# A change to a kernel

A Trainium2 kernel in Tile for eight cores. Each change is traced through the code before it is run; then its result is given, and at the end why.

## The inputs

From the reference program:

~~~python
D_MODEL = 1024
BATCH = 1
SEQ = 1024
DEPTH = 1
D_PLE = 256
GLA_HEADS = 4
GLA_DK = 64
GLA_DV = 128
GLA_KEY = GLA_HEADS * GLA_DK
GLA_VAL = GLA_HEADS * GLA_DV
GLA_GATE_RANK = 16
GLA_GATE_NORM = 16.0
GLA_CHUNK = 64
POOL_WINDOWS = (2, 4, 8, 16)
POOL_GROUPS = len(POOL_WINDOWS)
POOL_WIDTH = D_MODEL - GLA_VAL
POOL_GC = POOL_WIDTH // POOL_GROUPS
D_MIX = GLA_VAL + POOL_WIDTH
D_IN = 2 * GLA_KEY + 2 * GLA_VAL + GLA_GATE_RANK + POOL_WIDTH
D_FF = ((8 * D_MODEL + 3 * 256 - 1) // (3 * 256)) * 256
EPS = 1e-6
kernel_name = "hybrid_gla_multiscale_pool_block"
_drawn_inputs = setup_float32
def setup_float32(seed: int = 0) -> dict:
    key = jax.random.key(0)
    ks = jax.random.split(key, 20)
    f32 = jnp.float32
    def nrm(k, shape, fan_in):
        return jax.random.normal(k, shape, f32) * (fan_in ** -0.5)
    def gain(k, shape):
        return 1.0 + 0.02 * jax.random.normal(k, shape, f32)
    return {
        "x": jax.random.normal(ks[0], (BATCH, SEQ, D_MODEL), f32),
        "p": jax.random.normal(ks[1], (DEPTH, BATCH, SEQ, D_PLE), f32),
        "ln_mix": gain(ks[2], (DEPTH, D_MODEL)),
        "w_in": nrm(ks[3], (DEPTH, D_MODEL, D_IN), D_MODEL),
        "w_gate_lr": nrm(ks[4], (DEPTH, GLA_GATE_RANK, GLA_KEY), GLA_GATE_RANK),
        "b_gate": 0.1 * jax.random.normal(ks[5], (DEPTH, GLA_KEY), f32),
        "gla_norm": gain(ks[6], (DEPTH, GLA_DV)),
        "w_pool": nrm(ks[7], (DEPTH, POOL_GROUPS, POOL_GC, POOL_GC), POOL_GC),
        "pool_scale": gain(ks[8], (DEPTH, POOL_WIDTH)),
        "w_out": nrm(ks[9], (DEPTH, D_MIX, D_MODEL), D_MIX),
        "ln_ffn": gain(ks[10], (DEPTH, D_MODEL)),
        "w_ffn_gate": nrm(ks[11], (DEPTH, D_MODEL, D_FF), D_MODEL),
        "w_ffn_up": nrm(ks[12], (DEPTH, D_MODEL, D_FF), D_MODEL),
        "w_ffn_down": nrm(ks[13], (DEPTH, D_FF, D_MODEL), D_FF),
        "ln_ple": gain(ks[14], (DEPTH, D_MODEL)),
        "w_ple_gate": nrm(ks[15], (DEPTH, D_MODEL, D_MODEL), D_MODEL),
        "w_ple_proj": nrm(ks[16], (DEPTH, D_PLE, D_MODEL), D_PLE),
        "ln_final": gain(ks[17], (D_MODEL,)),
    }
def setup_float32(seed=0):
    import zlib
    import numpy as np
    out = dict(_drawn_inputs(seed))
    spreads = {}
    factors = {'ln_mix': 3.132,
     'b_gate': 3.434,
     'gla_norm': 66.372,
     'pool_scale': 59.291,
     'ln_ffn': 13.971,
     'ln_ple': 200.0,
     'ln_final': 23.755,
     'w_ple_gate': 24.136,
     'p': 8.0,
     'w_ple_proj': 8.0}
    for name, (base, spread) in spreads.items():
        noise = np.random.default_rng([zlib.crc32(name.encode()), seed]).standard_normal(out[name].shape)
        drawn = base * np.exp(spread * noise) if base else spread * noise
        out[name] = __import__('jax').numpy.asarray(drawn.astype(out[name].dtype))
    for name, factor in factors.items():
        out[name] = (out[name] * factor).astype(out[name].dtype)
    return out
def setup_inputs():
    return {k: jnp.asarray(v).astype(jnp.bfloat16) for k, v in setup_float32(0).items()}
~~~

## The kernel

This version passes the check below.

~~~python
import ml_dtypes
import numpy as np
from concourse import bass, mybir
from concourse.libnrt import (
    PhysicalAddress,
    get_dma_mask_from_physical,
    logical_to_physical_core_id,
)
from concourse.masks import make_identity
BF = mybir.dt.bfloat16
F32 = mybir.dt.float32
ENG = mybir.EngineType
OP = mybir.AluOpType
AF = mybir.ActivationFunctionType
AX = mybir.AxisListType
SYNC = mybir.DependencyInfo(mybir.DependencyClass.Sync, mybir.DependencyReason.DATA)
ALL = ("core_a", "core_b", "hbm")
EPS = 1e-6
WINDOWS = (2, 4, 8, 16)
def input_shard_spec():
    return {
        "x": (None, ALL, None),
        "p": (None, None, ALL, None),
        "w_ffn_gate": (None, None, "hbm"),
        "w_ffn_up": (None, None, "hbm"),
        "w_ffn_down": (None, "hbm", None),
    }
def _tables():
    out = np.zeros((8, 128, 200), np.float32)
    for core in range(8):
        for r in range(8):
            for s in range(8):
                out[core, :, r * 8 + s] = float(r < s < core)
            out[core, :, 64 + r] = 0.0 if r < core else -1e6
        for g, w in enumerate(WINDOWS):
            for i in range(16):
                cnt = min(core * 128 + i + 1, w)
                out[core, :, 72 + g * 16 + i] = 1.0 / cnt
                for j in range(i - cnt + 1, 0):
                    out[core, (core - 1) * 16 + 16 + j, 136 + g * 16 + i] = 1.0 / cnt
    return out.astype(ml_dtypes.bfloat16)
def kernel(tc, ins, outs):
    with tc.manual_schedule(engines={ENG.PE, ENG.Activation, ENG.DVE, ENG.Pool, ENG.SP}):
        _body(tc, ins, outs)
def _body(tc, ins, outs):
    nc = tc.nc
    out = outs[0]
    V, A, G, T = nc.vector, nc.scalar, nc.gpsimd, nc.tensor
    with (
        tc.sbuf_pool(name="sb", bufs=1) as P,
        tc.psum_pool(name="ps", bufs=1) as PS,
    ):
        def sb(name, shape, dt=BF, tag=None):
            return P.tile(shape, dt, name=name, tag=tag or name)
        def mm(name="mm"):
            return PS.tile([128, 512], F32, name=name, tag="mm", bufs=4)
        def acc(name="acc"):
            return PS.tile([128, 512], F32, name=name, tag="acc", bufs=2)
        def tr(name="tr"):
            return PS.tile([128, 1024], BF, name=name, tag="tr", bufs=2)
        queue = []
        def load(dst, src, eng=None, in_flight=1300000, after=None):
            i = (eng or nc.sync).dma_start(out=dst, in_=src)
            if after is not None:
                tc.add_manual_dep(i.ins, after.ins.name, SYNC, reason="leaves the queues to an exchange")
            size = 2 * int(np.prod(dst.shape))
            total = size
            for old, old_size in reversed(queue):
                if total + old_size > in_flight:
                    tc.add_manual_dep(i.ins, old.name, SYNC, reason="few loads in flight")
                    break
                total += old_size
            if eng is None:
                queue.append((i.ins, size))
        def gain_rows(name):
            return ins[name][0].rearrange("(k p) -> k p", p=128)
        gains_a = sb("gains_a", [8, 128])
        load(gains_a[:], gain_rows("ln_mix"), eng=nc.scalar)
        A.preload_act_table_set("natural_log_exp_and_others")
        xt = sb("xt", [128, 1024])
        load(xt[:], ins["x"][0])
        bg = sb("bg", [1, 256])
        load(bg[:], ins["b_gate"][0:1, :])
        warm = sb("warm", [128, 512])
        V.memset(warm[:], 0.0)
        ident = sb("ident", [128, 128])
        make_identity(nc, ident[:])
        ident = ident[:]
        win = sb("win", [128, 8, 2064], tag="bytes_a")
        win_d = ins["w_in"][0].rearrange("(k p) n -> p k n", p=128)
        def load_win(c0, c1, pieces):
            n = 8 // pieces
            for k in range(0, 8, n):
                load(win[:, k:k + n, c0:c1], win_d[:, k:k + n, c0:c1])
        wgl = sb("wgl", [16, 256])
        load_win(1536, 1552, 1)
        load_win(256, 512, 2)
        load(wgl[:], ins["w_gate_lr"][0])
        mI, mS, mK, mQ0, mQ1 = (sb(n, [128, 128]) for n in ("mI", "mS", "mK", "mQ0", "mQ1"))
        refs = sb("refs", [128, 2], F32)
        V.memset(mI[:], 1.0)
        V.memset(mQ1[:], 0.0)
        G.affine_select(out=mI[:], in_=mI[:], pattern=[[1, 128]], compare_op=OP.is_ge, fill=0.0, base=0, channel_multiplier=-1)
        V.tensor_copy(refs[:], mI[:, 31:96:64])
        V.tensor_scalar(mS[:], mI[:], -1.0, 1.0, op0=OP.mult, op1=OP.add)
        for h in range(2):
            hs = slice(64 * h, 64 * h + 64)
            V.tensor_scalar(mK[:, hs], mI[:, hs], -1.0, refs[:, h:h + 1], op0=OP.mult, op1=OP.add)
        V.tensor_scalar(mQ0[:], mI[:], refs[:, 0:1], None, op0=OP.subtract)
        V.tensor_scalar(mQ1[:, 64:128], mI[:, 64:128], refs[:, 1:2], None, op0=OP.subtract)
        mI, mS, mK, mQ0, mQ1 = (m[:] for m in (mI, mS, mK, mQ0, mQ1))
        amask = mI
        band = sb("band", [128, 4, 128])
        ptb = sb("ptb", [128, 4, 128])
        for g, w in enumerate(WINDOWS):
            G.affine_select(out=band[:, g], in_=mI, pattern=[[-1, 128]], compare_op=OP.is_ge, fill=0.0, base=w - 1, channel_multiplier=1)
            V.scalar_tensor_tensor(ptb[:, g], in0=band[:, g], scalar=1.0 / w, in1=ident, op0=OP.mult, op1=OP.subtract)
        load_win(512, 1024, 4)
        load_win(0, 256, 2)
        pid = nc.sync.partition_id()
        pre = sb("pre", [128, 200])
        load(pre[:], nc.inline_tensor(_tables().reshape(1024, -1), name="core_tbl")[bass.ds(pid * 128, 128)])
        load_win(1552, 2064, 4)
        gains_b = sb("gains_b", [21, 128])
        for name, r0, r1_ in (("ln_ffn", 0, 8), ("ln_ple", 8, 16), ("pool_scale", 16, 20), ("gla_norm", 20, 21)):
            load(gains_b[r0:r1_, :], gain_rows(name))
        load_win(1024, 1536, 4)
        wpool = sb("wpool", [128, 4, 128])
        load(wpool[:], ins["w_pool"][0].rearrange("g c d -> c g d"))
        wout = [sb("wout%d" % k, [128, 1024], tag="bytes_b%d" % k) for k in range(8)]
        wout_d = ins["w_out"][0].rearrange("(k p) n -> p k n", p=128)
        KO = (4, 5, 6, 7, 0, 1, 2, 3)
        for n in range(2):
            for k in KO:
                load(wout[k][:, n * 512:n * 512 + 512], wout_d[:, k, n * 512:n * 512 + 512])
        wg = sb("wg", [128, 8, 1408])
        wu = sb("wu", [128, 8, 1408])
        wd = sb("wd", [128, 11, 1024], tag="bytes_a")
        wg_d = ins["w_ffn_gate"][0].rearrange("(k p) n -> p k n", p=128)
        wu_d = ins["w_ffn_up"][0].rearrange("(k p) n -> p k n", p=128)
        wd_d = ins["w_ffn_down"][0].rearrange("(k p) n -> p k n", p=128)
        pt = sb("pt", [128, 256])
        wpp = sb("wpp", [128, 2, 1024])
        wpg = sb("wpg", [128, 8, 1024])
        wpg_d = ins["w_ple_gate"][0].rearrange("(k p) n -> p k n", p=128)
        lnf = sb("lnf", [128, 1024])
        def load_ffn(blocks, after=None):
            for b in blocks:
                c0, c1 = b * 256, min(1408, b * 256 + 256)
                for h in range(2):
                    for w, w_d in ((wg, wg_d), (wu, wu_d)):
                        load(w[:, 4 * h:4 * h + 4, c0:c1], w_d[:, 4 * h:4 * h + 4, c0:c1], after=after)
                        after = None
        load_ffn(range(3))
        def load_rest(after):
            load_ffn(range(3, 6), after)
            load(pt[:], ins["p"][0, 0])
            load(wpp[:], ins["w_ple_proj"][0].rearrange("(k p) n -> p k n", p=128))
            for k in range(11):
                load(wd[:, k], wd_d[:, k])
            for k in range(4):
                load(wpg[:, k], wpg_d[:, k])
        def load_last(after):
            for k in range(4, 8):
                load(wpg[:, k], wpg_d[:, k], after=after if k == 4 else None)
            load(lnf[:], ins["ln_final"][:].partition_broadcast(128))
        nhalf = sb("nhalf", [128, 8], F32)
        G.memset(nhalf[:], -0.5)
        def rstd(ms, ms2, name, cols=1, eps=EPS):
            r = sb(name, [128, cols], F32)
            G.tensor_scalar(r[:], ms, eps if ms2 is None else ms2, None if ms2 is None else eps, op0=OP.add,
                            op1=OP.bypass if ms2 is None else OP.add)
            G.tensor_tensor(r[:], r[:], nhalf[:, 0:cols], op=OP.pow)
            return r
        def transposes(ps, src, n, k0=0):
            for k in range(k0, k0 + n):
                T.transpose(ps[:, (k - k0) * 128:(k - k0 + 1) * 128], src[:, k * 128:(k + 1) * 128], ident)
        def fill(ps, n):
            for i in range(n):
                T.matmul(ps[:], lhsT=warm[:, 0:128], rhs=warm[:], start=True, stop=True)
        def evacuate_v(dst, ps, gain):
            V.tensor_tensor(dst, ps[:, 0:512].rearrange("p (k t) -> p k t", k=4),
                            gain.unsqueeze(2).to_broadcast([128, 4, 128]), op=OP.mult)
        def evacuate_a(dst, ps, gain):
            for k in range(4):
                A.activation(dst[:, k], ps[:, k * 128:k * 128 + 128], AF.Copy, scale=gain[:, k:k + 1])
        blast_all = sb("blast_all", [128, 8, 2], F32)
        st_all = sb("st_all", [128, 8, 256])
        ut_all = sb("ut_all", [128, 512])
        f_recv = [sb("f_recv%d" % i, [128, 512 + 2 * i]) for i in range(2)]
        d_recv = sb("d_recv", [128, 1024])
        with tc.collective(
            replica_groups=[list(range(8))],
            shared_outs=[t[:] for t in (blast_all, st_all, ut_all, *f_recv, d_recv)],
            sems=6,
        ) as cc:
            s_bl, s_st, s_ut, s_f0, s_f1, s_d = cc.sems
            def to_partner(dst, src, sem):
                for arm in tc.SwitchCoreId([ENG.Pool], n=128):
                    d = arm.pa.phys ^ 1
                    pa = PhysicalAddress.from_phys(d)
                    cc.remote_dma_fused([bass.RemoteDMATransfer(
                        dma_engine_mask=get_dma_mask_from_physical(arm.pa.phys, d), srcs=[src],
                        dsts=[bass.Dst(dst, rid=pa.rid, pnc=pa.pnc, write_sem=sem.sem)])])
                cc.wait_inc(sem, 16, acquire=[dst])
            wps = mm("wps")
            fill(wps, 5)
            gps = tr("gps")
            T.transpose(gps[:, 0:8], gains_a[:], ident[0:8, 0:8])
            gn_a = sb("gn_a", [128, 8], F32)
            V.tensor_copy(gn_a[:], gps[:, 0:8])
            sq = sb("sq", [128, 1024])
            ss1 = sb("ss1", [128, 1], F32)
            xps = [tr("xps") for i in range(2)]
            xT = sb("xT", [128, 8, 128])
            for i in range(2):
                transposes(xps[i], xt, 4, 4 * i)
            evacuate_v(xT[:, 0:4], xps[0], gn_a[:, 0:4])
            evacuate_a(xT[:, 4:8], xps[1], gn_a[:, 4:8])
            fill(wps, 2)
            T.matmul(wps[:, 0:256], lhsT=mI[0:1, :], rhs=bg[:], start=True, stop=True)
            bias = sb("bias", [128, 256], F32)
            A.copy(bias[:], wps[:, 0:256])
            V.scalar_tensor_tensor(sq[:], in0=xt[:], scalar=1.0 / 1024, in1=xt[:], op0=OP.mult, op1=OP.mult, accum_out=ss1[:])
            r1 = rstd(ss1[:], None, "r1")
            r1q = sb("r1q", [128, 1], F32)
            G.tensor_scalar(r1q[:], r1[:], 0.125, None, op0=OP.mult)
            def project(ps, c0, c1, ks=range(8)):
                for k in ks:
                    T.matmul(ps, lhsT=xT[:, k], rhs=win[:, k, c0:c1], start=k == 0, stop=k == 7)
            ps = mm("glr_ps")
            for k in range(8):
                T.matmul(ps[0:16, 0:128], lhsT=win[:, k, 1536:1552], rhs=xT[:, k], start=k == 0, stop=k == 7)
            glr = sb("glr", [16, 128])
            V.tensor_copy(glr[:], ps[0:16, 0:128])
            kps = acc("kps")
            project(kps[:, 0:256], 256, 512, range(4))
            ps = mm("lg_ps")
            T.matmul(ps[:, 0:256], lhsT=glr[:], rhs=wgl[:], start=True, stop=True)
            project(kps[:, 0:256], 256, 512, range(4, 8))
            lg = sb("lg", [128, 256], F32)
            V.scalar_tensor_tensor(lg[:], in0=ps[:, 0:256], scalar=r1[:], in1=bias[:], op0=OP.mult, op1=OP.add)
            la = sb("la", [128, 256], F32)
            A.activation(la[:], lg[:], AF.Abs)
            A.activation(la[:], la[:], AF.Exp, scale=-1.0)
            A.activation(la[:], la[:], AF.Ln, bias=1.0)
            gk = sb("gk", [128, 256])
            V.scalar_tensor_tensor(gk[:], in0=lg[:], scalar=0.0, in1=la[:], op0=OP.min, op1=OP.subtract)
            vps = acc("vps")
            project(vps[:], 512, 1024, range(6))
            ones = sb("ones", [128, 1])
            G.memset(ones[:], 1.0)
            cks = mm("cks")
            T.matmul(cks[:, 0:256], lhsT=mS, rhs=gk[:], start=True, stop=True)
            T.matmul(cks[:, 256:512], lhsT=mK, rhs=gk[:], start=True, stop=True)
            ci = mm("ci")
            for j in range(2):
                T.matmul(ci[:, 256 + j:257 + j], lhsT=gk[:, j * 128:(j + 1) * 128], rhs=ones[:], start=True, stop=True)
            project(vps[:], 512, 1024, (6, 7))
            cq = mm("cq")
            T.matmul(ci[:, 0:256], lhsT=mI, rhs=gk[:], start=True, stop=True)
            T.matmul(cq[:, 0:256], lhsT=mQ0, rhs=gk[:], start=True, stop=True)
            T.matmul(cq[:, 256:512], lhsT=mQ1, rhs=gk[:], start=True, stop=True)
            eks = sb("eks", [128, 512], F32)
            A.activation(eks[:, 0:256], cks[:, 0:256], AF.Exp, scale=1.0 / 16)
            blast = sb("blast", [128, 2], F32)
            V.tensor_copy(blast[:], ci[:, 256:258])
            inc = cc.remote_dma_broadcast_einops(blast_all[:], blast[:], remote_sem=s_bl, repeat="R p f -> S p R f")
            cc.wait_inc(s_bl, inc, acquire=[blast_all[:]])
            khat = sb("khat", [128, 256])
            V.scalar_tensor_tensor(khat[:], in0=kps[:, 0:256], scalar=r1[:], in1=eks[:, 0:256], op0=OP.mult, op1=OP.mult)
            v = sb("v", [128, 512])
            A.activation(v[:], vps[:], AF.Copy, scale=r1[:])
            A.activation(eks[:, 256:512], cks[:, 256:512], AF.Exp, scale=1.0 / 16)
            eq = sb("eq", [128, 768], F32)
            A.activation(eq[:, 512:768], ci[:, 0:256], AF.Exp, scale=1.0 / 16)
            A.activation(eq[:, 0:512], cq[:], AF.Exp, scale=1.0 / 16)
            sps = mm("sps")
            fill(sps, 1)
            for h in range(4):
                b = (h % 2) * 64
                T.matmul(sps[b:b + 64, (h // 2) * 128:(h // 2) * 128 + 128], lhsT=khat[:, h * 64:h * 64 + 64],
                         rhs=v[:, h * 128:h * 128 + 128], start=True, stop=True)
            st = sb("st", [128, 256])
            V.tensor_copy(st[:], sps[:, 0:256])
            inc = cc.remote_dma_broadcast_einops(st_all[:], st[:], remote_sem=s_st, repeat="R p f -> S p R f")
            cc.wait_inc(s_st, inc, acquire=[st_all[:]])
            ktil = sb("ktil", [128, 256])
            V.scalar_tensor_tensor(ktil[:], in0=kps[:, 0:256], scalar=r1[:], in1=eks[:, 256:512], op0=OP.mult, op1=OP.mult)
            qps = mm("qps")
            project(qps[:, 0:256], 0, 256)
            q3 = sb("q3", [128, 3, 256])
            for n in (2, 0, 1):
                V.scalar_tensor_tensor(q3[:, n], in0=qps[:, 0:256], scalar=r1q[:], in1=eq[:, n * 256:n * 256 + 256],
                                       op0=OP.mult, op1=OP.mult)
            ups = acc("ups")
            project(ups[:], 1552, 2064, range(4))
            qk = [tr("qk") for i in range(2)]
            srcs = (ktil[:, 0:128], ktil[:, 128:256], *(q3[:, n, j * 128:j * 128 + 128] for n in (2, 0, 1) for j in range(2)))
            qkT = sb("qkT", [128, 8, 128])
            for i in range(2):
                for n in range(4):
                    T.transpose(qk[i][:, n * 128:n * 128 + 128], srcs[4 * i + n], ident)
                A.copy(qkT[:, 4 * i:4 * i + 4], qk[i][:, 0:512].rearrange("p (n t) -> p n t", n=4))
            project(ups[:], 1552, 2064, range(4, 8))
            dsum = sb("dsum", [128, 2, 8, 8], F32)
            for j in range(2):
                V.tensor_tensor(dsum[:, j], pre[:, 0:64].rearrange("p (r s) -> p r s", r=8),
                                blast_all[:, :, j].unsqueeze(1).to_broadcast([128, 8, 8]), op=OP.mult)
            wr = sb("wr", [128, 2, 8], F32)
            V.tensor_reduce(wr[:], dsum[:], axis=AX.X, op=OP.add)
            V.tensor_tensor(wr[:], wr[:], pre[:, 64:72].unsqueeze(1).to_broadcast([128, 2, 8]), op=OP.add)
            A.activation(wr[:], wr[:], AF.Exp, scale=1.0 / 16)
            u = sb("u", [128, 512])
            A.activation(u[:], ups[:], AF.Copy, scale=r1[:])
            qw = sb("qw", [128, 2, 8, 128], tag="bytes_c")
            def weigh_v(j, r0, r1_):
                n = r1_ - r0
                V.tensor_tensor(qw[:, j, r0:r1_], qkT[:, 2 + j].unsqueeze(1).to_broadcast([128, n, 128]),
                                wr[:, j, r0:r1_].unsqueeze(2).to_broadcast([128, n, 128]), op=OP.mult)
            for r in range(5, 8):
                G.tensor_scalar(qw[:, 1, r], qkT[:, 3], wr[:, 1, r:r + 1], None, op0=OP.mult)
            for r in range(3):
                A.activation(qw[:, 1, r], qkT[:, 3], AF.Copy, scale=wr[:, 1, r:r + 1])
            weigh_v(0, 0, 8)
            at = sb("at", [128, 4, 128])
            for par in range(2):
                aps = mm("aps")
                b = par * 64
                for j in range(2):
                    T.matmul(aps[0:64, j * 128:j * 128 + 128], lhsT=qkT[b:b + 64, j, 0:64], rhs=qkT[b:b + 64, 4 + j, :], start=True, stop=True)
                    T.matmul(aps[64:128, j * 128:j * 128 + 128], lhsT=qkT[b:b + 64, j, 64:128], rhs=qkT[b:b + 64, 6 + j, :], start=True, stop=True)
                V.tensor_tensor(at[:, 2 * par:2 * par + 2, :], aps[:, 0:256].rearrange("p (j t) -> p j t", j=2),
                                amask.unsqueeze(1).to_broadcast([128, 2, 128]), op=OP.mult)
            weigh_v(1, 3, 5)
            gps = tr("gps")
            T.transpose(gps[:, 0:21], gains_b[:], ident[0:21, 0:21])
            gn = sb("gn", [128, 21], F32)
            V.tensor_copy(gn[:], gps[:, 0:21])
            inc = cc.remote_dma_broadcast_einops(ut_all[:], u[112:128, :], remote_sem=s_ut, repeat="R p f -> S (R p) f")
            cc.wait_inc(s_ut, inc, acquire=[ut_all[:]])
            edge = sb("edge", [128, 4, 16], F32)
            V.tensor_tensor(edge[:], band[:, :, 0:16], pre[:, 72:136].rearrange("p (g t) -> p g t", g=4), op=OP.mult)
            V.tensor_tensor(ptb[:, :, 0:16], edge[:], ident[:, 0:16].unsqueeze(1).to_broadcast([128, 4, 16]), op=OP.subtract)
            opss = [mm("ops") for par in range(2)]
            fill(opss[0], 1)
            gps2 = acc("gps2")
            ssq = sb("ssq", [128, 4], F32)
            ro = []
            for j in range(2):
                js = slice(j * 128, j * 128 + 128)
                project(gps2[:], 1024, 1536, (2 * j, 2 * j + 1))
                for r in range(8):
                    for par in range(2):
                        b = par * 64
                        T.matmul(opss[par][:, js], lhsT=qw[b:b + 64, j, r], rhs=st_all[b:b + 64, r, js], start=r == 0, stop=False)
                for par in range(2):
                    h = 2 * j + par
                    T.matmul(opss[par][:, js], lhsT=at[:, 2 * par + j, :], rhs=v[:, h * 128:h * 128 + 128], start=False, stop=True)
                for par in range(2):
                    h = 2 * j + par
                    A.activation(sq[:, h * 128:h * 128 + 128], opss[par][:, js], AF.Square, scale=128 ** -0.5, accum_out=ssq[:, h:h + 1])
                ro.append(rstd(ssq[:, 2 * j:2 * j + 2], None, "ro%d" % j, 2))
                if j == 0:
                    A.preload_act_table_set("silu_and_others")
            project(gps2[:], 1024, 1536, (4, 5))
            pps = mm("pps")
            for g in range(4):
                gs = slice(g * 128, g * 128 + 128)
                T.matmul(pps[:, gs], lhsT=u[:, gs], rhs=ptb[:, g], start=True, stop=False)
                T.matmul(pps[:, g * 128:g * 128 + 16], lhsT=ut_all[:, gs], rhs=pre[:, 136 + g * 16:152 + g * 16], start=False, stop=True)
            project(gps2[:], 1024, 1536, (6, 7))
            sg = sb("sg", [128, 512], F32)
            pT = sb("pT", [128, 512])
            A.copy(pT[:], pps[:])
            A.activation(sg[:, 0:256], gps2[:, 0:256], AF.Silu, scale=r1[:])
            A.activation(sg[:, 256:512], gps2[:, 256:512], AF.Silu, scale=r1[:])
            og = sb("og", [128, 4, 128])
            oh = sb("oh", [128, 256], F32)
            for h in range(2):
                V.tensor_scalar(oh[:, h * 128:h * 128 + 128], opss[h][:, 0:128], ro[0][:, h:h + 1], None, op0=OP.mult)
            V.tensor_tensor(og[:, 0:2].rearrange("p h t -> p (h t)"), oh[:], sg[:, 0:256], op=OP.mult)
            for h in (2, 3):
                V.scalar_tensor_tensor(og[:, h], in0=opss[h % 2][:, 128:256], scalar=ro[1][:, h % 2:h % 2 + 1],
                                       in1=sg[:, h * 128:h * 128 + 128], op0=OP.mult, op1=OP.mult)
            hps = [acc("hps") for n in range(2)]
            def residual(n):
                T.matmul(hps[n][:], lhsT=ident, rhs=xt[:, n * 512:n * 512 + 512], start=True, stop=False)
            residual(0)
            yps = mm("yps")
            for g in range(4):
                gs = slice(g * 128, g * 128 + 128)
                T.matmul(yps[:, gs], lhsT=wpool[:, g], rhs=pT[:, gs], start=True, stop=True)
            mixT = sb("mixT", [128, 8, 128])
            evacuate_a(mixT[:, 4:8], yps, gn[:, 16:20])
            ones2 = sb("ones2", [128, 128])
            G.memset(ones2[:], 1.0)
            h1 = sb("h1", [128, 1024], F32, tag="bytes_d")
            hb = sb("hb", [128, 1024])
            fT = [sb("fT%d" % i, [128, 512 + 2 * i]) for i in range(2)]
            fTv = [f[:, 0:512].rearrange("p (k t) -> p k t", k=4) for f in fT]
            ss2 = sb("ss2", [128, 4], F32)
            def w_out_half(n, ks, c0=0, c1=512):
                for k in ks:
                    T.matmul(hps[n][:, c0:c1], lhsT=mixT[:, k], rhs=wout[k][:, n * 512 + c0:n * 512 + c1], start=False, stop=k == 3)
            def hb_part(i):
                V.tensor_copy(hb[:, 256 * i:256 * i + 256], hps[i // 2][:, i % 2 * 256:i % 2 * 256 + 256])
            def fps_part(i):
                fps = tr("fps")
                transposes(fps, hb, 2, 2 * i)
                return fps[:, 0:256].rearrange("p (k t) -> p k t", k=2)
            def evacuate_f(i, fps):
                ks = slice(i % 2 * 2, i % 2 * 2 + 2)
                if i == 0:
                    for k in range(2):
                        A.activation(fTv[0][:, k], fps[:, k], AF.Copy, scale=gn[:, k:k + 1])
                else:
                    V.tensor_tensor(fTv[i // 2][:, ks], fps, gn[:, 2 * i:2 * i + 2].unsqueeze(2).to_broadcast([128, 2, 128]), op=OP.mult)
            ot = tr("ot")
            residual(1)
            for h in (0, 1):
                T.transpose(ot[:, h * 128:h * 128 + 128], og[:, h], ident)
            w_out_half(0, KO[0:1])
            for h in (2, 3):
                T.transpose(ot[:, h * 128:h * 128 + 128], og[:, h], ident)
            V.tensor_scalar(mixT[:, 0:4], ot[:, 0:512].rearrange("p (h t) -> p h t", h=4), gn[:, 20:21], None, op0=OP.mult)
            w_out_half(0, KO[1:4])
            w_out_half(0, KO[4:8])
            hb_part(0)
            hb_part(1)
            w_out_half(1, KO[0:2])
            evacuate_f(0, fps_part(0))
            w_out_half(1, KO[2:3])
            evacuate_f(1, fps_part(1))
            A.activation(sq[:, 0:512], hb[:, 0:512], AF.Square, scale=1.0 / 32, accum_out=ss2[:, 0:1])
            A.copy(h1[:, 0:512], hps[0][:])
            to_partner(f_recv[0][:], fT[0][:], s_f0)
            w_out_half(1, KO[3:8])
            hb_part(2)
            hb_part(3)
            for i in (2, 3):
                A.activation(sq[:, 256 * i:256 * i + 256], hb[:, 256 * i:256 * i + 256], AF.Square, scale=1.0 / 32, accum_out=ss2[:, i - 1:i])
            A.copy(h1[:, 512:1024], hps[1][:])
            G.tensor_tensor(ss2[:, 3:4], ss2[:, 0:1], ss2[:, 1:2], op=OP.add)
            r2 = rstd(ss2[:, 2:3], ss2[:, 3:4], "r2")
            def factor_row(parts, name):
                dg = sb(name + "_diag", [128, 2, 128])
                V.tensor_tensor(dg[:], ident.unsqueeze(1).to_broadcast([128, 2, 128]),
                                parts.unsqueeze(2).to_broadcast([128, 2, 128]), op=OP.mult)
                ps = PS.tile([128, 512], F32, name="row_ps", tag="tr", bufs=2)
                for i in range(2):
                    T.matmul(ps[:, 0:128], lhsT=ones2[:], rhs=dg[:, i], start=i == 0, stop=i == 1)
                row = sb(name, [128, 128], F32)
                V.tensor_copy(row[:], ps[:, 0:128])
                return row
            act = {"own": sb("act_own", [128, 11, 128]), "par": sb("act_par", [128, 11, 128])}
            fin = {"own": fTv, "par": [f[:, 0:512].rearrange("p (k t) -> p k t", k=4) for f in f_recv]}
            row = {}
            behind = []
            def gate_up_mm(who, j, ps, ks, sides=(0, 1)):
                js = slice(j * 128, j * 128 + 128)
                for side in sides:
                    w, c = ((wg, 0), (wu, 128))[side]
                    for k in ks:
                        T.matmul(ps[:, c:c + 128], lhsT=w[:, k, js], rhs=fin[who][k // 4][:, k % 4],
                                 start=k == 0 and c == 0, stop=k == 7 and c == 128)
            def finish_act():
                who, j, gu, sl = behind.pop(0)
                V.tensor_tensor(act[who][:, j], gu[:, 1], sl[:], op=OP.mult)
            def gate_up_act(who, j, ps):
                gu = P.tile([128, 2, 128], F32, name="gu_s", tag="gu_s", bufs=3)
                V.tensor_tensor(gu[:], ps[:, 0:256].rearrange("p (c t) -> p c t", c=2),
                                row[who][:].unsqueeze(1).to_broadcast([128, 2, 128]), op=OP.mult)
                sl = P.tile([128, 128], F32, name="sl", tag="sl", bufs=3)
                A.activation(sl[:], gu[:, 0], AF.Silu)
                behind.append((who, j, gu, sl))
                if len(behind) > 1:
                    finish_act()
            def gate_up(who, j):
                ps = mm("gu")
                gate_up_mm(who, j, ps, range(8))
                gate_up_act(who, j, ps)
            first = {who: [mm("gu") for j in range(2)] for who in ("own", "par")}
            gate_up_mm("own", 0, first["own"][0], range(4), (0,))
            evacuate_f(2, fps_part(2))
            gate_up_mm("own", 1, first["own"][1], range(4), (0,))
            evacuate_f(3, fps_part(3))
            for j in range(2):
                gate_up_mm("own", j, first["own"][j], range(4), (1,))
            G.tensor_copy(fT[1][:, 512:513], r2[:])
            last = G.tensor_tensor(fT[1][:, 513:514], r2[:], fT[1][:, 512:513], op=OP.subtract)
            load_rest(last)
            to_partner(f_recv[1][:], fT[1][:], s_f1)
            for j in range(2):
                gate_up_mm("par", j, first["par"][j], range(4))
            for j in range(2):
                gate_up_mm("own", j, first["own"][j], range(4, 8), (0,))
            row["own"] = factor_row(fT[1][:, 512:514], "row_own")
            for j in range(2):
                gate_up_mm("own", j, first["own"][j], range(4, 8), (1,))
                gate_up_act("own", j, first["own"][j])
            second = {"own": [acc("gu") for j in range(2)], "par": [mm("gu") for j in range(2)]}
            for side in range(2):
                for j in range(2):
                    gate_up_mm("own", 2 + j, second["own"][j], range(4), (side,))
            for j in range(2):
                gate_up_mm("par", 2 + j, second["par"][j], range(4))
            for j in range(2):
                gate_up_mm("par", j, first["par"][j], range(4, 8))
            row["par"] = factor_row(f_recv[1][:, 512:514], "row_par")
            for j in range(2):
                gate_up_act("par", j, first["par"][j])
            for who in ("own", "par"):
                for j in range(2):
                    gate_up_mm(who, 2 + j, second[who][j], range(4, 8))
                    gate_up_act(who, 2 + j, second[who][j])
            for j in range(4, 9):
                gate_up("par", j)
                gate_up("own", j)
            pp_ps = tr("pp_ps")
            transposes(pp_ps, pt, 2)
            ptT = sb("ptT", [128, 2, 128])
            V.tensor_copy(ptT[:], pp_ps[:, 0:256].rearrange("p (k t) -> p k t", k=2))
            pph = sb("pph", [128, 1024])
            def ple_proj(n):
                ps = mm("pp")
                for k in range(2):
                    T.matmul(ps[:], lhsT=ptT[:, k], rhs=wpp[:, k, n * 512:n * 512 + 512], start=k == 0, stop=k == 1)
                A.activation(pph[:, n * 512:n * 512 + 512], ps[:], AF.Copy, scale=0.5)
            for j in range(9, 11):
                gate_up("par", j)
                gate_up("own", j)
                ple_proj(j - 9)
            finish_act()
            first_sp, first_act = pid == 0, nc.scalar.partition_id() == 0
            gat = [sb("gat%d" % r, [128, 1024], tag="bytes_b%d" % r) for r in range(1, 8)]
            def down(ps, who, n, js=range(11)):
                for j in js:
                    T.matmul(ps[:], lhsT=act[who][:, j], rhs=wd[:, j, n * 512:n * 512 + 512], start=j == 0, stop=j == 10)
            d_send = sb("d_send", [128, 1024])
            dps = [acc() for n in range(2)]
            for j in range(8):
                for n in range(2):
                    down(dps[n], "par", n, (j,))
            for n in range(2):
                down(dps[n], "par", n, range(8, 11))
            A.copy(d_send[:, 0:512], dps[0][:])
            load_last(V.tensor_copy(d_send[:, 512:1024], dps[1][:]))
            to_partner(d_recv[:], d_send[:], s_d)
            dps = [acc() for n in range(2)]
            down(dps[0], "own", 0)
            h2 = sb("h2", [128, 512], F32)
            h1p = sb("h1p", [128, 512], F32)
            h2b = sb("h2b", [128, 1024])
            ss3 = sb("ss3", [128, 2], F32)
            hp = sb("hp", [128, 1024], F32, tag="bytes_c")
            eps_ = [tr("eps")]
            eT = sb("eT", [128, 8, 128])
            gple = gn[:, 8:16]
            half = [slice(n * 512, n * 512 + 512) for n in range(2)]
            for n in range(2):
                V.tensor_tensor(h1[:, half[n]], h1[:, half[n]], d_recv[:, half[n]], op=OP.add)
            G.tensor_tensor(h1p[:], h1[:, half[1]], pph[:, half[1]], op=OP.add)
            V.tensor_tensor(h2[:, half[0]], dps[0][:], h1[:, half[0]], op=OP.add)
            A.copy(h2b[:, half[0]], h2[:, half[0]])
            A.activation(sq[:, half[0]], h2[:, half[0]], AF.Square, scale=1.0 / 16, accum_out=ss3[:, 0:1])
            V.tensor_tensor(hp[:, half[0]], h2[:, half[0]], pph[:, half[0]], op=OP.add)
            down(dps[1], "own", 1, range(8))
            transposes(eps_[0], h2b, 4)
            evacuate_v(eT[:, 0:4], eps_[0], gple[:, 0:4])
            down(dps[1], "own", 1, range(8, 11))
            for i in range(2):
                V.tensor_tensor(h2b[:, 512 + 256 * i:768 + 256 * i], dps[1][:, 256 * i:256 * i + 256], h1[:, 512 + 256 * i:768 + 256 * i], op=OP.add)
            cols = [slice(0, 320), slice(320, 672), slice(672, 896), slice(896, 1024)]
            lo = [mm("lo") for c in cols]
            def logits(c, ks):
                for k in ks:
                    T.matmul(lo[c][:, 0:cols[c].stop - cols[c].start], lhsT=eT[:, k], rhs=wpg[:, k, cols[c]], start=k == 0, stop=k == 7)
            logits(0, range(4))
            logits(1, range(1))
            eps_ = [tr("eps") for i in range(2)]
            for i in range(2):
                transposes(eps_[i], h2b, 2, 4 + 2 * i)
                V.tensor_tensor(eT[:, 4 + 2 * i:6 + 2 * i], eps_[i][:, 0:256].rearrange("p (k t) -> p k t", k=2),
                                gple[:, 4 + 2 * i:6 + 2 * i].unsqueeze(2).to_broadcast([128, 2, 128]), op=OP.mult)
            V.tensor_tensor(hp[:, half[1]], dps[1][:], h1p[:], op=OP.add)
            logits(1, range(1, 4))
            A.activation(sq[:, half[1]], h2b[:, half[1]], AF.Square, scale=1.0 / 16, accum_out=ss3[:, 1:2])
            logits(0, range(4, 8))
            logits(1, range(4, 8))
            logits(2, range(8))
            logits(3, range(8))
            r3h = rstd(ss3[:, 0:1], ss3[:, 1:2], "r3h", eps=4 * EPS)
            th = sb("th", [128, 1024])
            h3 = sb("h3", [128, 1024], F32)
            ss4 = sb("ss4", [128, 5], F32)
            G.memset(ss4[:, 4:5], EPS)
            def tanh(c):
                A.activation(th[:, cols[c]], lo[c][:, 0:cols[c].stop - cols[c].start], AF.Tanh, scale=r3h[:])
            def gated(c):
                V.tensor_tensor(h3[:, cols[c]], th[:, cols[c]], hp[:, cols[c]], op=OP.add)
            def times_pp(eng, c):
                eng.tensor_tensor(th[:, cols[c]], th[:, cols[c]], pph[:, cols[c]], op=OP.mult)
            def square(c):
                A.activation(sq[:, cols[c]], h3[:, cols[c]], AF.Square, scale=1.0 / 32, accum_out=ss4[:, c:c + 1])
            yl = sb("yl", [128, 1024], F32, tag="bytes_d")
            def times_ln(eng, c0, c1):
                eng.tensor_tensor(yl[:, c0:c1], h3[:, c0:c1], lnf[:, c0:c1], op=OP.mult)
            for c in range(4):
                tanh(c)
            times_pp(V, 0)
            gated(0)
            square(0)
            times_ln(G, 0, 320)
            times_pp(V, 1)
            gated(1)
            square(1)
            times_ln(G, 320, 672)
            times_pp(V, 2)
            times_pp(V, 3)
            gated(2)
            gated(3)
            V.scalar_tensor_tensor(sq[:, cols[2]], in0=h3[:, cols[2]], scalar=1.0 / 1024, in1=h3[:, cols[2]],
                                   op0=OP.mult, op1=OP.mult, accum_out=ss4[:, 2:3])
            square(3)
            ms4 = sb("ms4", [128, 1], F32)
            V.tensor_reduce(ms4[:], ss4[:], axis=AX.X, op=OP.add)
            r4 = sb("r4", [128, 1], F32)
            G.tensor_tensor(r4[:], ms4[:], nhalf[:, 0:1], op=OP.pow)
            times_ln(V, 672, 1024)
            y = sb("y", [128, 1024])
            V.tensor_scalar(y[:, 0:640], yl[:, 0:640], r4[:], None, op0=OP.mult)
            A.activation(y[:, 640:1024], yl[:, 640:1024], AF.Copy, scale=r4[:])
        nc.sync.dma_start(out=out[0, 0:128, :], in_=y[:], cond=first_sp)
        with tc.collective(replica_groups=[list(range(8))], shared_outs=[g[:] for g in gat], sems=7, stream="out") as cc:
            for arm in tc.SwitchCoreId([ENG.Pool], n=256):
                first_core = arm.logical - arm.logical % 8
                phys = [logical_to_physical_core_id(first_core + r, arm.node_id_4, trn_type="TRN2") for r in range(8)]
                r = arm.logical % 8
                pa = PhysicalAddress.from_phys(phys[0])
                if r == 0:
                    cc.wait_entry_barrier(synchronizes=[g[:] for g in gat])
                    for s in range(7):
                        cc.wait_inc(cc.sems[s], bin(get_dma_mask_from_physical(phys[s + 1], phys[0])).count("1"), acquire=[gat[s][:]])
                else:
                    cc.remote_dma_fused([bass.RemoteDMATransfer(
                        dma_engine_mask=get_dma_mask_from_physical(arm.pa.phys, phys[0]), srcs=[y[:]],
                        dsts=[bass.Dst(gat[r - 1][:], rid=pa.rid, pnc=pa.pnc, write_sem=cc.sems[r - 1].sem)])])
        for r in range(1, 8):
            eng, first = (nc.sync, first_sp) if r % 2 else (nc.scalar, first_act)
            eng.dma_start(out=out[0, r * 128:r * 128 + 128, :], in_=gat[r - 1][:], cond=first)
~~~

## The check

Each version is built for the chip and then run in the instruction-level simulator with its race detector on. The run must end, and the outputs must be finite and agree with the reference within bounds. A version can fail by a data race, a semaphore race, a deadlock, NaN or inf, wrong values, a read of memory that it has not written, or a refusal by the build. The simulator fills memory that was never written with NaN and refuses most reads of bytes that still belong to an earlier tile. Tile gives a tile its slot at its first write; tiles of one tag take their slots in the order in which the code first writes them, while other ready work may be reordered; a deadlock over slots is found when the kernel is built.

## Change 1, to the kernel above

~~~diff
--- before.py
+++ after.py
@@ -624,9 +624,9 @@
                                    op0=OP.mult, op1=OP.mult, accum_out=ss4[:, 2:3])
             square(3)
             ms4 = sb("ms4", [128, 1], F32)
-            V.tensor_reduce(ms4[:], ss4[:], axis=AX.X, op=OP.add)
+            V.tensor_reduce(ms4[:], ss4[:, 0:3], axis=AX.X, op=OP.add)
             r4 = sb("r4", [128, 1], F32)
-            G.tensor_tensor(r4[:], ms4[:], nhalf[:, 0:1], op=OP.pow)
+            G.tensor_scalar(r4[:], ss4[:, 3:4], ms4[:], nhalf[:, 0:1], op0=OP.add, op1=OP.pow)
             times_ln(V, 672, 1024)
             y = sb("y", [128, 1024])
             V.tensor_scalar(y[:, 0:640], yl[:, 0:640], r4[:], None, op0=OP.mult)
~~~

### Trace

1. The diff has one hunk with two altered lines. The `V.tensor_reduce` into `ms4` now reads `ss4[:, 0:3]` instead of `ss4[:]` (five columns). The `G.tensor_tensor` pow on `ms4` becomes a `G.tensor_scalar` reading `ss4[:, 3:4]`, with pointer scalars `ms4[:]` and `nhalf[:, 0:1]`, op0 add and op1 pow, into `r4[:]`. SBUF only; no pool tag, PSUM bank, semaphore or shape of a tile changes.

2. The columns of `ss4`, a [128, 5] F32 tile. `square(0)` writes column 0 through `accum_out=ss4[:, c:c + 1]`, `square(1)` column 1, the `V.scalar_tensor_tensor` with `accum_out=ss4[:, 2:3]` column 2, `square(3)` column 3, and `G.memset(ss4[:, 4:5], EPS)` column 4. Before the change the sum was c0+c1+c2+c3+EPS.

3. After the change `ms4` = c0+c1+c2, and `r4` = (c3 + ms4)^(-0.5). The four column ranges 0:320, 320:672, 672:896, 896:1024 are all covered, so the mean square over 1024 columns is complete: scale 1/32 squared is 1/1024, and the V line uses 1/1024 directly.

4. Column 4, holding EPS = 1e-6, now has no reader. Does losing EPS move the output? `h3` is th*pph + hp, where `times_pp` and `gated` give half-of-projection times (tanh+1) plus the residual h2. The residual holds x with unit variance and much larger mixing terms, since `gla_norm` is scaled by 66 and `pool_scale` by 59. The mean square per row is at least of order 1, so 1e-6 is a relative change near 5e-7 or less in r4, far under bf16 rounding of `y`. A zero row would give an infinite pow, but no row of these random inputs is zero. The dropped EPS does not show.

5. Is the new operand form legal on GpSimd? The kernel has G.tensor_scalar with two scalar operands: in `rstd`, `G.tensor_scalar(r[:], ms, ms2, eps, op0=OP.add, op1=OP.add)`, where ms2 is `ss3[:, 1:2]`, a pointer, and eps an immediate. A pointer scalar followed by an immediate thus exists; two pointers are new. The Trainium skill's scalar-operand page says of the Vector engine that two [P, 1] scalars in one instruction must share a dtype; `ms4` and `nhalf` are both F32. For GpSimd the Trainium skill does not say separately, but the same instruction carries both scalars. All operands are SBUF, so GpSimd's lack of PSUM access is not touched.

6. Is pow as op1 of a tensor_scalar accepted? `rstd` uses OP.pow on GpSimd through `tensor_tensor`, so the ALU operation exists there. In the tensor_scalar form pow takes (in0 op0 scalar1) as base and scalar2 as exponent: (c3+ms4)^(-0.5). Operand order is direct, with no reverse flag, matching the base-first order of `tensor_tensor(r, r, nhalf, pow)`. `nhalf` is [128, 8] all -0.5 by `G.memset(nhalf[:], -0.5)`, written long before.

7. Ordering: who writes `ss4[:, 3:4]` before Pool reads it? `square(3)` on Activation. Earlier the DVE reduce waited on it and Pool waited on DVE. Now Pool reads column 3 itself. Tile records each tile access and emits the semaphores for read-after-write, so Pool gets a wait on Activation directly as well as on DVE for `ms4`. The accumulator is an output named in `accum_out`, hence tracked; the old reduce depended on the same tracking.

8. Under `tc.manual_schedule` order per engine follows the code. Pool's neighbours are `times_ln(G, 320, 672)` before and nothing on `h3` after; the wait on `square(3)` cannot cycle, since Activation's `square(3)` needs only `gated(3)` on DVE, which needs `times_pp(V, 3)` and `tanh(3)`. The reduce on DVE needs columns 0 and 1 from Activation, finished earlier, and column 2 from DVE itself, a same-engine read-after-write that the skill says needs a semaphore; Tile supplies it as before.

9. Does `tensor_reduce` into F32 from a [128, 3] F32 slice meet a low-precision check? Both are F32, so none applies. Its output stays [128, 1]. Partition ranges all start at 0.

10. The riskiest new access is Pool's read of `ss4[:, 3:4]` with two pointer scalars; it closes on `square(3)` as tracked writer and on equal F32 dtypes. The remaining doubt is whether the builder takes two pointers with pow on Pool. The numbers agree to well within bf16, so a pass is the forecast.

Verdict before the run: it passes the check (chance of passing: 88 in 100).

### Result

The version was refused by the build.

~~~text
AssertionError: tensor_scalar on nc.gpsimd: op0=add and op1=pow must each be one of bypass, add, subtract, mult, max, min, is_equal, is_gt, is_ge, is_le, is_lt, the Pool engine's TENSOR_SCALAR op set (neuron-cc: NCC_IXCG966 "Instruction engine check failed (Pool)"; a bit-vector op pair is a Vector-engine-only form there, NCC_IBIR766). not_equal and the bit-vector ops run on nc.vector.tensor_scalar; divide, pow, mod and abs_max on neither engine's tensor_scalar
~~~

## Trying a fix

The message refuses a `tensor_scalar` on `nc.gpsimd` with op0=add and op1=pow: add is in the Pool engine's set for that instruction, pow is not, and the Vector engine's `tensor_scalar` lacks it too. The only such pair is the changed line `G.tensor_scalar(r4[:], ss4[:, 3:4], ms4[:], nhalf[:, 0:1], op0=OP.add, op1=OP.pow)`; the shortened reduce is not at fault. Every other Pool `tensor_scalar` uses mult, add or bypass. A repair has to add column 3 on Pool and raise to the power in a `tensor_tensor`. `rstd` does exactly that, and its call for `r3h` already passes a pointer addend followed by an immediate eps. Calling it for `r4` also puts back the EPS that the three-column reduce dropped with column 4.

~~~diff
--- before.py
+++ after.py
@@ -626,6 +626,5 @@
             ms4 = sb("ms4", [128, 1], F32)
             V.tensor_reduce(ms4[:], ss4[:, 0:3], axis=AX.X, op=OP.add)
-            r4 = sb("r4", [128, 1], F32)
-            G.tensor_scalar(r4[:], ss4[:, 3:4], ms4[:], nhalf[:, 0:1], op0=OP.add, op1=OP.pow)
+            r4 = rstd(ss4[:, 3:4], ms4[:], "r4")
             times_ln(V, 672, 1024)
             y = sb("y", [128, 1024])
~~~

The patched call emits an add-add `tensor_scalar` and a pow `tensor_tensor`, both forms that the passing version builds for `r3h`. The tile `r4` keeps its name, shape and dtype, so SBUF use is unchanged, and the sum is again four columns plus EPS. One Pool instruction is added, and its waits on `square(3)` and the reduce form no cycle. Column 4 of `ss4` is written and never read, a small remaining risk. Chance of passing: 95 in 100.

The patched version passed the check.

The run confirms that the build accepts an add-add `tensor_scalar` followed by a pow `tensor_tensor`; the patched version was not run on a chip. The patch cures the fault and keeps the three-column reduce. It gives up the fusion into one Pool instruction and leaves column 4's memset unread. "A repair has to add column 3 on Pool" is too strong: restoring the five-column reduce would also serve.

## Why change 1 failed

The message states the deciding rule: an operation is allowed or refused per instruction form, and both slots of the form are held to its set. The assertion fires when the line is built, so operand dtypes, data and ordering never come into play. Before the change, the power for `r4` was taken by a `tensor_tensor` of `ms4` and `nhalf`, outside that rule.

On a chip. The build refuses this version, so no program exists and nothing reaches a chip.

The trace in hindsight. Step 6 went wrong: "`rstd` uses OP.pow on GpSimd through `tensor_tensor`, so the ALU operation exists there." It carried legality from one instruction form to another. `rstd` itself showed the warning sign: it does the add with `G.tensor_scalar` and then spends a separate `G.tensor_tensor` on pow with a tile of -0.5, although, where `ms2` is None and `op1` is only a bypass, an immediate exponent as `op1` would have merged the two if the form were legal. No `tensor_scalar` in the kernel above uses pow, so the form had no support in the printed code. Step 10 did name "two pointers with pow on Pool" as a doubt, yet rated it low.

Step 5 examined the count and dtype of the scalars, which the message does not object to. Step 4's loss of EPS is a real dropped term, which the patched version restores as the immediate in `rstd`; its harmlessness was argued from input scales and no run tested it.

To carry over. When a change puts an operation into a `tensor_scalar`, by a fusion or otherwise, check each of `op0` and `op1` against the operation set of that instruction on that engine; pow working in `tensor_tensor` does not make it legal in `tensor_scalar`, on `nc.gpsimd` or on `nc.vector`.
